# A change to a kernel

A Trainium2 kernel in Tile. Each change is traced through the code before it is run; then its result is given, and at the end why.

## The inputs

From the reference program:

~~~python
D_MODEL = 1024
BATCH = 1
SEQ = 512
DEPTH = 2
N_META = 16
D_CONV = D_MODEL
CONV_WIDTH = 31
D_RWKV = D_MODEL
HEAD_SIZE = 64
N_RWKV_HEADS = D_RWKV // HEAD_SIZE
RANK_W = 64
RANK_A = 64
RANK_G = 128
D_FF = 2816
LN_EPS = 1e-5
GN_EPS = 64e-5
ALPHA = (2 * DEPTH) ** 0.25
BETA = (8 * DEPTH) ** -0.25
RWKV_COLS = 3 * D_RWKV + RANK_W + RANK_A + RANK_G
N_IN = 2 * D_CONV + RWKV_COLS + 2 * D_MODEL
kernel_name = "hybrid_conformer_rwkv7_macaron_deepnorm"
_drawn_inputs = setup_inputs
def setup_inputs(seed: int = 0) -> dict:
    key = jax.random.key(seed)
    ks = iter(jax.random.split(key, 40))
    nrm = lambda shape, s: jax.random.normal(next(ks), shape, jnp.float32) * s
    gain = lambda shape: 1.0 + nrm(shape, 0.02)
    D, F, Ld = D_MODEL, D_FF, DEPTH
    return {
        "x": nrm((BATCH, SEQ, D), 1.0),
        "meta_tokens": nrm((N_META, D), 1.0),
        "ln1_g": gain((Ld, D)), "ln1_b": nrm((Ld, D), 0.02),
        "ffn1_wg": nrm((Ld, D, F), D ** -0.5),
        "ffn1_wu": nrm((Ld, D, F), D ** -0.5),
        "ffn1_wd": nrm((Ld, F, D), F ** -0.5 * BETA),
        "w_in": nrm((Ld, D, N_IN), D ** -0.5),
        "time_mix": jax.random.uniform(next(ks), (Ld, RWKV_COLS), jnp.float32),
        "conv_w": nrm((Ld, CONV_WIDTH, D_CONV), CONV_WIDTH ** -0.5),
        "conv_b": nrm((Ld, D_CONV), 0.02),
        "conv_ln_g": gain((Ld, D_CONV)), "conv_ln_b": nrm((Ld, D_CONV), 0.02),
        "conv_wo": nrm((Ld, D_CONV, D), D_CONV ** -0.5),
        "w0": jax.random.uniform(next(ks), (Ld, D_RWKV), jnp.float32, -6.0, 1.0),
        "w_up": nrm((Ld, RANK_W, D_RWKV), 0.5 * RANK_W ** -0.5),
        "a0": nrm((Ld, D_RWKV), 0.1),
        "a_up": nrm((Ld, RANK_A, D_RWKV), RANK_A ** -0.5),
        "g_up": nrm((Ld, RANK_G, D_RWKV), RANK_G ** -0.5),
        "k_k": 0.85 + nrm((Ld, D_RWKV), 0.02),
        "k_a": gain((Ld, D_RWKV)),
        "r_k": nrm((Ld, N_RWKV_HEADS, HEAD_SIZE), 0.1),
        "lnx_g": gain((Ld, D_RWKV)), "lnx_b": nrm((Ld, D_RWKV), 0.02),
        "rwkv_wo": nrm((Ld, D_RWKV, D), D_RWKV ** -0.5),
        "w_out": nrm((Ld, D, D), D ** -0.5 * BETA),
        "ln2_g": gain((Ld, D)), "ln2_b": nrm((Ld, D), 0.02),
        "ffn2_wg": nrm((Ld, D, F), D ** -0.5),
        "ffn2_wu": nrm((Ld, D, F), D ** -0.5),
        "ffn2_wd": nrm((Ld, F, D), F ** -0.5 * BETA),
        "ln3_g": gain((Ld, D)), "ln3_b": nrm((Ld, D), 0.02),
    }
def setup_inputs(seed=0):
    import zlib
    import numpy as np
    out = dict(_drawn_inputs(seed))
    spreads = {}
    factors = {'conv_b': 8.0,
     'conv_ln_g': 8.0,
     'conv_ln_b': 8.0,
     'w_up': 8.0,
     'a0': 8.0,
     'k_k': 8.0,
     'k_a': 8.0,
     'lnx_g': 8.0,
     'lnx_b': 8.0}
    for name, (base, spread) in spreads.items():
        noise = np.random.default_rng([zlib.crc32(name.encode()), seed]).standard_normal(out[name].shape)
        drawn = base * np.exp(spread * noise) if base else spread * noise
        out[name] = __import__('jax').numpy.asarray(drawn.astype(out[name].dtype))
    for name, factor in factors.items():
        out[name] = (out[name] * factor).astype(out[name].dtype)
    return out
~~~

## The kernel

This version passes the check below. Parts that the changes do not touch are left out, as marked.

~~~python
from contextlib import ExitStack
import concourse.bass as bass
import concourse.tile as tile
from concourse import mybir
from concourse.masks import make_identity
F32 = mybir.dt.float32
F32R = mybir.dt.float32r
AF = mybir.ActivationFunctionType
ALU = mybir.AluOpType
AX = mybir.AxisListType
PSUM = bass.MemoryType.PSUM
DRAM = bass.MemoryType.DRAM
P = 128
D = 1024
KT = D // P
SEQ = 512
NM = 16
T = NM + SEQ
# ... lines 19 to 22 left out
TAPS = 31
HS = 64
C = 64
NCH = SEQ // C
# ... lines 27 to 29 left out
DECAY = 0.6065306597126334
# ... lines 31 to 34 left out
class Trunk:
# ... lines 36 to 45 left out
    def wunit(self, *srcs):
        srcs = [s if isinstance(s, tuple) else (slice(0, P), s) for s in srcs]
        kt = srcs[0][1].shape[1]
        raw = self.wp.tile([P, KT, P], F32, name="w_raw", bufs=WB[0])
        hi = self.wp.tile([P, KT, P], F32R, name="w_hi", bufs=WB[1])
        lo = self.wp.tile([P, KT, P], F32R, name="w_lo", bufs=WB[1])
        for r, src in srcs:
            self.nc.sync.dma_start(out=raw[r, :kt], in_=src)
        self.split(raw[:, :kt], hi[:, :kt], lo[:, :kt])
        return hi, lo
    def halves(self, x, t0, n):
        return x[:, t0:t0 + 2 * n].rearrange("p (h n) -> p h n", h=2)
    def mac(self, pm, w, x, t0, n, nk, wk=0, xk=0, first=True, last=True):
        hi, lo = w
        xh, xl = x
        nc = self.nc
        for k in range(nk):
            for j, (a, b) in enumerate(((hi, xh), (hi, xl), (lo, xh))):
                for h in range(2):
                    s = t0 + h * n
                    nc.tensor.matmul(
                        pm[:, h, :n], a[:, wk + k, :], b[:, xk + k, s:s + n],
                        start=first and k == 0 and j == 0,
                        stop=last and k == nk - 1 and j == 2)
    def setup(self):
        nc, tc, ctx = self.nc, self.tc, self.ctx
        cp = self.cp = ctx.enter_context(tc.tile_pool(name="const", bufs=1))
        self.lp = ctx.enter_context(tc.tile_pool(name="layer", bufs=2))
        self.wp = ctx.enter_context(tc.tile_pool(name="weights", bufs=3))
        self.dp = ctx.enter_context(tc.tile_pool(name="scratch", bufs=1, space=DRAM))
        self.ident = cp.tile([P, P], F32, name="ident")
# ... lines 77 to 79 left out
        self.bones = cp.tile([P, P], F32, name="bones")
# ... lines 81 to 109 left out
    def load_x(self):
        nc, tc = self.nc, self.tc
        with tc.tile_pool(name="xin", bufs=1) as xp, \
                tc.tile_pool(name="xin_ps", bufs=3, space=PSUM) as pp:
# ... lines 114 to 120 left out
            for o in range(KT):
                ps = pp.tile([P, 2, 512], F32, name="ps")
                cs = slice(o * P, (o + 1) * P)
# ... lines 124 to 132 left out
    def layer_vectors(self, l):
        nc, tc, lp = self.nc, self.tc, self.lp
        with tc.tile_pool(name=f"vec{l}", bufs=1) as vp, \
                tc.tile_pool(name=f"vec_ps{l}", bufs=2, space=PSUM) as pp:
# ... lines 137 to 148 left out
            ps = pp.tile([P, 512], F32, name="ps")
# ... lines 150 to 156 left out
            ps = pp.tile([P, 512], F32, name="ps")
# ... lines 158 to 162 left out
            self.nkk = lp.tile([P, KT], F32, name="nkk")
            nc.vector.tensor_scalar_mul(self.nkk, self.v8("k_k"), -1.0)
# ... lines 165 to 170 left out
    def v1(self, name, o):
        i = VECS.index(name) * KT + o
        return self.vec[:, i:i + 1]
    def layer_norm(self, y, ssum, t0, n, gname, bname, pool, psp, dst, silu=False, keep=None):
        nc = self.nc
        for h in range(2):
# ... lines 177 to 180 left out
            sq = pool.tile([P, KT, 264], F32, name="ln_sq", bufs=1)
# ... lines 182 to 209 left out
    def residual(self, y, o, t0, n):
        s = slice(t0, t0 + 2 * n)
        for part in self.x:
            self.nc.vector.scalar_tensor_tensor(
                y[:, o, s], part[:, o, s].bitcast(F32), ALPHA, y[:, o, s],
                op0=ALU.mult, op1=ALU.add)
    def ffn(self, l, which, t0, n, gname, bname, final=False):
# ... lines 217 to 220 left out
        with tc.tile_pool(name=f"ffn{l}{which}", bufs=2) as fp, \
                tc.tile_pool(name=f"ffn_ps{l}{which}", bufs=1, space=PSUM) as pp:
            y = fp.tile([P, KT, T], F32, name="y", bufs=1)
            ssum = fp.tile([P, T], F32, name="ssum", bufs=1)
            for fh in range(2):
                hh = fp.tile([P, FH, T], F32R, name="hh", bufs=1)
                hl = fp.tile([P, FH, T], F32R, name="hl", bufs=1)
                for f in range(FH):
                    fc = fh * FH + f
                    cs = slice(fc * P, (fc + 1) * P)
                    w = self.wunit(wg[:, :, cs])
                    pg = pp.tile([P, 2, 512], F32, name="mm", bufs=3)
                    self.mac(pg, w, self.x, t0, n, KT)
                    w = self.wunit(wu[:, :, cs])
                    pu = pp.tile([P, 2, 512], F32, name="mm", bufs=3)
                    self.mac(pu, w, self.x, t0, n, KT)
                    g = fp.tile([P, T], F32, name="g")
                    gv = self.halves(g, t0, n)
                    nc.scalar.activation(gv, pg[:, :, :n], AF.Silu)
                    nc.vector.tensor_tensor(gv, gv, pu[:, :, :n], op=ALU.mult)
                    s = slice(t0, t0 + 2 * n)
                    self.split(g[:, s], hh[:, f, s], hl[:, f, s])
                for o in range(KT):
                    cs = slice(o * P, (o + 1) * P)
                    pd = pp.tile([P, 2, 512], F32, name="mm", bufs=3)
                    for a, b in ((0, 6), (6, FH)):
                        w = self.wunit(wd[:, fh * FH + a:fh * FH + b, cs])
                        self.mac(pd, w, (hh, hl), t0, n, b - a, xk=a, first=a == 0, last=b == FH)
                    yv = self.halves(y[:, o, :], t0, n)
# ... lines 250 to 252 left out
                    else:
                        nc.vector.scalar_tensor_tensor(yv, pd[:, :, :n], 0.5, yv,
                                                       op0=ALU.mult, op1=ALU.add)
                        self.add_sum(ssum, y, o, t0, n)
            with tc.tile_pool(name=f"ln{l}{which}", bufs=2) as np_:
                class St:
                    def tile(s_, shape, dt, name):
                        return pp.tile(shape, dt, name=name, bufs=2)
                self.layer_norm(y, ssum, t0, n, gname, bname, np_, St(),
                                None if final else self.x)
                if final:
                    self.store(y, t0, n, np_, pp)
    def store(self, y, t0, n, pool, pp):
        nc = self.nc
        for i in range(SEQ // P):
            ps = pp.tile([P, 2, 512], F32, name="mm", bufs=3)
            a = t0 + i * P
            for o in range(KT):
                nc.tensor.transpose(ps[:, o // 4, (o % 4) * P:(o % 4 + 1) * P],
                                    y[:, o, a:a + P], self.ident)
            ot = pool.tile([P, D], F32, name="ot", bufs=2)
            nc.vector.tensor_copy(ot[:, 0:512], ps[:, 0, :])
            nc.scalar.copy(ot[:, 512:1024], ps[:, 1, :])
            nc.sync.dma_start(out=self.out[0, i * P:(i + 1) * P, :], in_=ot)
    def mixer(self, l, last):
        nc, tc = self.nc, self.tc
# ... lines 279 to 307 stand in the diff
    def proj(self, col):
        w = self.wunit(self.w_in[:, :, col * P:(col + 1) * P])
        pm = self.mm()
        self.mac(pm, w, self.x, 0, T // 2, KT)
        return pm
    def tv(self, x):
        return self.halves(x, 0, T // 2)
    def pv(self, pm):
        return pm[:, :, :T // 2]
    def token_mix(self, pm, i, out):
        nc = self.nc
        e = self.e1[self.e1i]
        self.e1i ^= 1
        nc.scalar.activation(self.halves(e, 1, T // 2), self.pv(pm), AF.Copy,
                             scale=self.tm[:, i:i + 1])
        nc.vector.scalar_tensor_tensor(self.tv(out), self.pv(pm), self.omtm[:, i:i + 1],
                                       self.tv(e[:, 0:T]), op0=ALU.mult, op1=ALU.add)
    def tmp(self, name="tmp", bufs=4, dt=F32):
        return self.mp.tile([P, T], dt, name=name, bufs=bufs)
    def mixer_begin(self):
        nc, mp = self.nc, self.mp
        z = self.tmp()
        self.token_mix(self.proj(40), 24, z)
        nc.scalar.activation(z[0:64, :], z[0:64, :], AF.Tanh)
        self.wa = (mp.tile([P, T], F32R, name="wah"), mp.tile([P, T], F32R, name="wal"))
        self.split(z, *self.wa)
        z = self.tmp()
        self.token_mix(self.proj(41), 25, z)
# ... lines 336 to 361 stand in the diff
            if j == 0:
                nc.scalar.activation(acc[:, a:], x, AF.Identity, scale=w,
                                     bias=self.v1("conv_b", ct))
            elif ct in CONV_POOL:
                pr = mp.tile([P, T], F32, name="cprod", bufs=1)
                nc.scalar.activation(pr[:, a:], x, AF.Copy, scale=w)
                nc.gpsimd.tensor_tensor(acc[:, a:], acc[:, a:], pr[:, a:], op=ALU.add)
            else:
# ... lines 370 to 387 stand in the diff
            pm = self.mm()
            r = slice(r0, r0 + 64)
            for j, (a, b) in enumerate(((0, 0), (0, 1), (1, 0))):
                for h in range(2):
                    nc.tensor.matmul(pm[:, h, :T // 2], (hi, lo)[a][r, 0, :],
# ... lines 393 to 398 stand in the diff
        pa = lora(64)
# ... lines 400 to 455 stand in the diff
            nc.tensor.matmul(pn[:, h, :T // 2], rk,
# ... lines 457 to 463 stand in the diff
    def sc(self):
# ... lines 465 to 472 stand in the diff
            for e in range(2):
# ... lines 474 to 481 stand in the diff
                                    .rearrange("a (x g t) -> a x g t", g=2, t=NM),
                                    self.msk0[:, None].to_broadcast([NM, 4, 2, NM]), op=ALU.mult)
            nc.sync.dma_start(out=self.ms0[q, e::2].rearrange("h j t -> j h t"),
                              in_=s0[:, e, :, 1, 0, :])
# ... lines 486 to 524 stand in the diff
        for j in range(31):
            w = 31 - j
            t = mp.tile([96, 256], F32, name="sub", bufs=1)
            tv = t[:L, 0:w * (j + 1)].rearrange("s (t i) -> s t i", t=w)
            nc.vector.tensor_tensor(tv, M[:L, j, j + 1:, None].to_broadcast([L, w, j + 1]),
# ... lines 530 to 659 stand in the diff
        for out, a1, b1, a2, b2 in items:
            m = self.nc.tensor.matmul(out, a1, b1, start=True, stop=False)
            if prev is not None:
                self.nosync(m, prev)
            prev = self.nc.tensor.matmul(out, a2, b2, start=False, stop=True)
            self.nosync(prev, m)
    def group_norm(self, y, np_, m):
        nc, mp = self.nc, self.mp
        g = 4 * m
        yv = y.rearrange("p m h v -> p (m h) v")
        st = mp.tile([P, 16], F32, name="gn_st", bufs=2)
        sq = mp.tile([P, NCH * 4, 32], F32, name="b4", bufs=4)
        sq = sq.rearrange("p a b -> p (a b)").rearrange("p (g v) -> p g v", v=HS)
        sb = st[:np_, :g, None].to_broadcast([np_, g, HS])
        nc.vector.reduce_sum(st[:np_, :g], yv, axis=AX.X)
        nc.vector.tensor_scalar_mul(st[:np_, :g], st[:np_, :g], 1.0 / HS)
        nc.vector.tensor_tensor(yv, yv, sb, op=ALU.subtract)
        nc.scalar.activation(sq[:np_, :g], yv, AF.Square)
        nc.vector.reduce_sum(st[:np_, :g], sq[:np_, :g], axis=AX.X)
        nc.scalar.activation(st[:np_, :g], st[:np_, :g], AF.Sqrt, scale=1.0 / HS,
                             bias=self.eps[:np_, 1:2])
        nc.vector.reciprocal(st[:np_, :g], st[:np_, :g])
        nc.vector.tensor_tensor(yv, yv, sb, op=ALU.mult)
    def post(self, q, Q, ysb, y0):
        nc, mp = self.nc, self.mp
        self.group_norm(ysb, P, NCH // 2)
        if y0 is not None:
            self.group_norm(y0, NM, 1)
        graw = mp.tile([P, 2, P], F32, name="graw", bufs=1)
        ghi = mp.tile([P, 2, P], F32R, name="ghi", bufs=1)
# ... lines 690 to 693 left out
        for p in range(2):
            i = 2 * q + p
            bon = self.tmp("bon", 1)
            yf = self.tmp("yf", 1)
            a = self.t0
            nc.sync.dma_start(out=bon[:, a:], in_=self.bs[i * P:(i + 1) * P, a:])
            for g, (b, e) in enumerate(((a, NM + 2 * P), (NM + 2 * P, T))):
                pt = self.sm("tr")
                if g == 0 and y0 is not None:
                    nc.tensor.transpose(pt[:, 0:NM], y0[:, 0, 2 * p:2 * p + 2, :],
                                        self.ident[:NM, :NM])
                for j in range(2):
                    o = NM + (2 * g + j) * P - b
                    nc.tensor.transpose(pt[:, o:o + P], ysb[:, 2 * g + j, 2 * p:2 * p + 2, :],
                                        self.ident)
                nc.scalar.activation(yf[:, b:e], pt[:, 0:e - b], AF.Identity,
                                     bias=self.v1("lnx_b", i), scale=self.v1("lnx_g", i))
                nc.vector.tensor_tensor(yf[:, b:e], yf[:, b:e], bon[:, b:e], op=ALU.add)
                pg = self.sc()[:, 0, :]
                for j, (w, x) in enumerate(((ghi, 0), (ghi, 1), (glo, 0))):
                    nc.tensor.matmul(pg[:, 0:e - b], w[:, p, :], self.sg[x][:, b:e],
                                     start=j == 0, stop=j == 2)
                nc.vector.tensor_tensor(yf[:, b:e], yf[:, b:e], pg[:, 0:e - b], op=ALU.mult)
            nc.sync.dma_start(out=self.ys[i * P:(i + 1) * P, a:], in_=yf[:, a:])
    def mixer_end(self):
        nc, tc, l = self.nc, self.tc, self.l
        t0, n = self.t0, self.n
        s = slice(t0, t0 + 2 * n)
        with tc.tile_pool(name=f"join{l}", bufs=1) as jp, \
                tc.tile_pool(name=f"join_ps{l}", bufs=1, space=PSUM) as pp:
            big = lambda: jp.tile([P, KT, T], F32, name="big", bufs=2)
            parts = lambda: (jp.tile([P, KT, T], F32R, name="bh", bufs=2),
                             jp.tile([P, KT, T], F32R, name="bl", bufs=2))
            class St:
                def tile(s_, shape, dt, name):
# ... lines 729 to 746 stand in the diff
                        nc.vector.tensor_tensor(gv, gv, po[:, :, :n], op=ALU.mult)
                        nc.vector.tensor_tensor(hv, hv, gv, op=ALU.add)
            yr = parts()
            yrv = self.ys.rearrange("(o p) t -> p o t", p=P)
            for o in range(KT):
                raw = jp.tile([P, T], F32, name="yraw", bufs=2)
# ... lines 753 to 759 stand in the diff
            for o in range(KT):
                nc.sync.dma_start(out=cv[:, o, s], in_=csv[:, o, s])
# ... lines 762 to 768 stand in the diff
            y = big()
            wo = self.d["w_out"][l].rearrange("(k p) c -> p k c", p=P)
            ssum = jp.tile([P, T], F32, name="ssum", bufs=1)
            for o in range(KT):
                w = self.wunit(wo[:, :, o * P:(o + 1) * P])
                po = mm()
                self.mac(po, w, hp, t0, n, KT)
                nc.scalar.copy(self.halves(y[:, o, :], t0, n), po[:, :, :n])
                self.residual(y, o, t0, n)
                self.add_sum(ssum, y, o, t0, n)
            self.layer_norm(y, ssum, t0, n, "ln2_g", "ln2_b", jp, St(), self.x)
# ... lines 780 to 791 left out
_INS = ["x", "meta_tokens", "ln1_g", "ln1_b", "ffn1_wg", "ffn1_wu", "ffn1_wd", "w_in",
        "time_mix", "conv_w", "conv_b", "conv_ln_g", "conv_ln_b", "conv_wo", "w0", "w_up",
        "a0", "a_up", "g_up", "k_k", "k_a", "r_k", "lnx_g", "lnx_b", "rwkv_wo", "w_out",
        "ln2_g", "ln2_b", "ffn2_wg", "ffn2_wu", "ffn2_wd", "ln3_g", "ln3_b"]
def kernel(**inputs):
# ... lines 797 to 801 left out
    for name in _INS:
        a = _np.ascontiguousarray(inputs[name])
        arrays[f"in_{name}_dram"] = a
        aps[name] = nc.dram_tensor(f"in_{name}_dram", a.shape, mybir.dt.from_np(a.dtype),
                                   kind="ExternalInput").ap()
    out = nc.dram_tensor("out_0_dram", (1, SEQ, D), F32, kind="ExternalOutput").ap()
# ... lines 808 to 811 left out
~~~

## The check

Each version is built for the chip and then run in the instruction-level simulator with its race detector on. The run must end, and the outputs must be finite and agree with the reference within bounds. A version can fail by a data race, a semaphore race, a deadlock, NaN or inf, wrong values, a read of memory that it has not written, or a refusal by the build. The simulator fills memory that was never written with NaN and refuses most reads of bytes that still belong to an earlier tile. Tile gives a tile its slot at its first write; tiles of one tag take their slots in the order in which the code first writes them, while other ready work may be reordered; a deadlock over slots is found when the kernel is built.

## Change 1, to the kernel above

~~~diff
--- before.py
+++ after.py
@@ -279,29 +279,46 @@
         self.l, self.last = l, last
         self.t0, self.n = (NM, SEQ // 2) if last else (0, T // 2)
         self.w_in = self.d["w_in"][l].rearrange("(k p) c -> p k c", p=P)
-        self.ys = self.dp.tile([D, T], F32, name=f"yscr{l}")
-        self.bs = self.dp.tile([D, T], F32, name=f"bscr{l}")
-        self.cs = self.dp.tile([D, T], F32, name=f"cscr{l}")
-        self.ms = self.dp.tile([4, NCH * 4, C, C], F32, name=f"mscr{l}")
-        self.ms0 = self.dp.tile([4, 4, NM, NM], F32, name=f"mscr0{l}")
-        self.xs = self.dp.tile([4, 3, NCH * 4, 32, 32], F32, name=f"xscr{l}")
-        self.xs0 = self.dp.tile([4, 4, 32, 32], F32, name=f"xscr0{l}")
+        dram = lambda name, shape: self.dp.tile(shape, F32, name=f"{name}{l}")
+        self.ys = dram("yscr", [D, T])
+        self.cs = dram("cscr", [D, T])
+        self.bs = dram("bscr", [D, T])
+        self.gs = dram("gscr", [2 * D, T])
+        self.ms = dram("mscr", [4, NCH * 4, C, C])
+        self.ms0 = dram("mscr0", [4, 4, NM, NM])
+        self.xs = dram("xscr", [4, 3, NCH * 4, 32, 32])
+        self.xs0 = dram("xscr0", [4, 4, 32, 32])
         with tc.tile_pool(name=f"mix{l}", bufs=1) as mp, \
                 tc.tile_pool(name=f"mix_ps{l}", bufs=1, space=PSUM) as pp:
             self.mp, self.pp = mp, pp
             self.mixer_begin()
-            Q = self.prep(0)
+            fill = []
+            for ct in range(KT):
+                fill += [lambda ct=ct: self.glu_b(ct), lambda ct=ct: self.glu_a(ct)]
+            fill += [lambda o=o: self.gate(o) for o in range(2 * KT)]
+            def filler(n):
+                for _ in range(min(n, len(fill))):
+                    fill.pop(0)()
+            Q = self.prep()
             self.prep_pair(0, 0, Q)
+            filler(2)
+            self.prep_pair(0, 1, Q)
+            self.scores(0, Q)
             for q in range(4):
-                self.prep_pair(q, 1, Q)
-                self.scores(q, Q)
-                self.glu(2 * q), self.glu(2 * q + 1)
                 N = None
                 if q < 3:
-                    N = self.prep(q + 1)
+                    filler(1)
+                    N = self.prep()
                     self.prep_pair(q + 1, 0, N)
-                self.scan(q, Q)
+                    filler(1)
+                else:
+                    filler(4)
+                self.scan(q, Q, filler)
+                if q < 3:
+                    self.prep_pair(q + 1, 1, N)
+                    self.scores(q + 1, N)
                 Q = N
+            filler(len(fill))
         self.mixer_end()
     def mm(self):
         return self.pp.tile([P, 2, 512], F32, name="mm", bufs=2)
@@ -336,26 +353,24 @@
         nc.scalar.activation(z, z, AF.Sigmoid)
         self.sg = (mp.tile([P, T], F32R, name="sgh"), mp.tile([P, T], F32R, name="sgl"))
         self.split(z, *self.sg)
-        self.sb = []
-        for i in range(2):
-            sb = mp.tile([P, NCH, 4, C], F32, name=f"sb{i}")
-            nc.vector.memset(sb[32:64, :, :, 0:32], 0.0)
-            self.sb.append(sb)
+        self.sb = mp.tile([P, NCH, 4, 2 * C], F32, name="sb")
+        nc.vector.memset(self.sb[32:64, :, :, 0:32], 0.0)
         self.u = []
         for i in range(2):
             u = mp.tile([P, TAPS - 1 + T], F32, name=f"u{i}")
             nc.vector.memset(u[:, 0:TAPS - 1], 0.0)
             self.u.append(u)
-    def glu(self, ct):
+    def glu_b(self, ct):
+        pb = self.proj(8 + ct)
+        self.glu_s = self.tmp("glus", 1)
+        self.nc.scalar.activation(self.tv(self.glu_s), self.pv(pb), AF.Sigmoid)
+    def glu_a(self, ct):
         nc, mp = self.nc, self.mp
-        pb = self.proj(8 + ct)
-        s = self.tmp()
-        nc.scalar.activation(self.tv(s), self.pv(pb), AF.Sigmoid)
         pa = self.proj(ct)
         u = self.u[ct % 2]
-        nc.vector.tensor_tensor(self.halves(u, TAPS - 1, T // 2), self.pv(pa), self.tv(s),
-                                op=ALU.mult)
-        a, m = self.t0, T - self.t0
+        nc.vector.tensor_tensor(self.halves(u, TAPS - 1, T // 2), self.pv(pa),
+                                self.tv(self.glu_s), op=ALU.mult)
+        a = self.t0
         acc = mp.tile([P, T], F32, name="cacc", bufs=2)
         for j in range(TAPS):
             w, x = self.cw[:, ct, j:j + 1], u[:, a + j:T + j]
@@ -370,18 +385,24 @@
                 nc.vector.scalar_tensor_tensor(acc[:, a:], x, w, acc[:, a:],
                                                op0=ALU.mult, op1=ALU.add)
         nc.sync.dma_start(out=self.cs[ct * P:(ct + 1) * P, a:], in_=acc[:, a:])
-    def prep(self, q):
+    def gate(self, o):
+        pg = self.proj(50 + o if o < KT else 42 + o - KT)
+        s = self.tmp("glus", 1)
+        self.nc.scalar.activation(self.tv(s), self.pv(pg), AF.Sigmoid)
+        a = self.t0
+        self.nc.sync.dma_start(out=self.gs[o * P:(o + 1) * P, a:], in_=s[:, a:])
+    def prep(self):
         return {"G": [], "FB": [], "v": [],
-                "pc": self.mp.tile([HS, 4, NCH + 1], F32, name="pc", bufs=2)}
+                "pc": self.mp.tile([P, 4, NCH + 1], F32, name="pc", bufs=2)}
     def prep_pair(self, q, p, Q):
-        nc, mp, pp = self.nc, self.mp, self.pp
+        nc, mp = self.nc, self.mp
         pc = Q["pc"]
         i = 2 * q + p
         cs = slice(i * P, (i + 1) * P)
         hi, lo = self.wunit(*((r, self.d[nme][self.l][:, None, cs])
                               for r, nme in ((slice(0, 64), "w_up"), (slice(64, P), "a_up"))))
         G = mp.tile([P, 2, 2, T], F32, name="G", bufs=3)
-        FB = mp.tile([P, 2 * T], F32, name="FB", bufs=3)
+        FB = mp.tile([P, 2 * T], F32, name="FB", bufs=2)
         Q["G"].append(G)
         Q["FB"].append(FB)
         def lora(r0):
@@ -393,6 +414,11 @@
                                      self.wa[b][r, h * (T // 2):(h + 1) * (T // 2)],
                                      start=j == 0, stop=j == 2)
             return pm
+        chunks = lambda x: x[:, NM:].rearrange("p (c t) -> p c t", t=C)
+        kp = self.tmp("kp", 1)
+        self.token_mix(self.proj(16 + 8 + i), 8 + i, kp)
+        sq = self.tmp()
+        nc.scalar.activation(sq, kp, AF.Square, scale=self.v1("k_k", i))
         pw = lora(0)
         cum = self.tmp()
         nc.scalar.activation(self.tv(cum), self.pv(pw), AF.Sigmoid, bias=self.v1("w0", i))
@@ -400,56 +426,65 @@
         a = self.tmp("a", 1)
         nc.scalar.activation(self.tv(a), self.pv(pa), AF.Sigmoid, bias=self.v1("a0", i))
         nc.vector.tensor_tensor_scan(cum, self.smask, cum, 0.0, op0=ALU.mult, op1=ALU.add)
+        tr = self.sm("tr")
+        for j in range(4):
+            nc.tensor.matmul(tr[:, 2 * j:2 * j + 2], sq[:, NM + j * P:NM + (j + 1) * P],
+                             self.bones[:, ::HS], start=True, stop=True)
+        nc.tensor.matmul(tr[0:NM, 8:10], sq[:, 0:NM], self.bones[:, ::HS], start=True, stop=True)
+        rs = mp.tile([P, 10], F32, name="rs", bufs=1)
+        rx = mp.tile([P, 4, 2, HS], F32, name="rx", bufs=1)
+        rx0 = mp.tile([NM, 2, HS], F32, name="rx0", bufs=1)
+        for np_, c0, c1, x in ((P, 0, 8, rx.rearrange("p j h v -> p (j h) v")),
+                               (NM, 8, 10, rx0)):
+            s = rs[0:np_, c0:c1]
+            nc.scalar.activation(s, tr[0:np_, c0:c1], AF.Sqrt)
+            nc.vector.tensor_scalar_max(s, s, 1e-12)
+            nc.vector.reciprocal(s, s)
+            nc.vector.tensor_copy(x, s[:, :, None].to_broadcast([np_, c1 - c0, HS]))
+        pn = self.mm()
+        for j in range(4):
+            nc.tensor.transpose(pn[:, 0, j * P:(j + 1) * P], rx[:, j], self.ident)
+        nc.tensor.transpose(pn[:, 1, 0:NM], rx0, self.ident[:NM, :NM])
+        nk = self.tmp()
+        for o, x, y in ((nk[:, NM:], kp[:, NM:], pn[:, 0, :]),
+                        (nk[:, :NM], kp[:, :NM], pn[:, 1, 0:NM])):
+            nc.vector.scalar_tensor_tensor(o, x, self.nkk[:, i:i + 1], y,
+                                           op0=ALU.mult, op1=ALU.mult)
         pi = mp.tile([P, 1 + NM + NCH * (C + 1)], F32, name="pi", bufs=1)
         nc.vector.memset(pi[:, 0:1], 1.0)
         nc.vector.memset(pi[:, NM + 1::C + 1], 1.0)
         pim = pi[:, NM + 1:].rearrange("p (c t) -> p c t", t=C + 1)
-        cm = cum[:, NM:].rearrange("p (c t) -> p c t", t=C)
         nc.scalar.activation(pi[:, 1:NM + 1], cum[:, 0:NM], AF.Exp, scale=-DECAY)
-        nc.scalar.activation(pim[:, :, 1:], cm, AF.Exp, scale=-DECAY)
+        nc.scalar.activation(pim[:, :, 1:], chunks(cum), AF.Exp, scale=-DECAY)
         pinv = self.tmp("pinv", 1)
         nc.scalar.activation(pinv, cum, AF.Exp, scale=DECAY)
         for h in range(2):
-            nc.vector.tensor_copy(pc[:, 2 * p + h, :], pi[h * HS:(h + 1) * HS, NM::C + 1])
-        kp = self.tmp("kp", 1)
-        self.token_mix(self.proj(16 + 8 + i), 8 + i, kp)
-        sq = self.tmp()
-        nc.scalar.activation(sq, kp, AF.Square, scale=self.v1("k_k", i))
-        pn = self.mm()
-        for h in range(2):
-            nc.tensor.matmul(pn[:, h, :T // 2], self.bones,
-                             sq[:, h * (T // 2):(h + 1) * (T // 2)], start=True, stop=True)
-        rn = self.tmp()
-        nc.scalar.activation(self.tv(rn), self.pv(pn), AF.Sqrt)
-        nc.vector.tensor_scalar_max(rn, rn, 1e-12)
-        nc.vector.reciprocal(rn, rn)
-        nc.vector.scalar_tensor_tensor(rn, kp, self.nkk[:, i:i + 1], rn,
-                                       op0=ALU.mult, op1=ALU.mult)
+            nc.vector.tensor_copy(pc[HS:P, 2 * p + h, :], pi[h * HS:(h + 1) * HS, NM::C + 1])
+        def decayed(out, x, shift):
+            nc.vector.tensor_tensor(out[:, 0:NM], x[:, 0:NM], pi[:, shift:shift + NM],
+                                    op=ALU.mult)
+            nc.vector.tensor_tensor(chunks(out), chunks(x), pim[:, :, shift:shift + C],
+                                    op=ALU.mult)
+        r = self.tmp("r", 1)
+        self.token_mix(self.proj(16 + i), i, r)
         k2 = self.tmp("k2", 1)
         nc.vector.tensor_scalar(k2, a, self.v1("k_a", i), self.omka[:, i:i + 1],
                                 op0=ALU.mult, op1=ALU.add)
         nc.vector.tensor_tensor(k2, kp, k2, op=ALU.mult)
-        nc.vector.scalar_tensor_tensor(a, rn, -1.0, a, op0=ALU.mult, op1=ALU.mult)
-        r = self.tmp("r", 1)
-        self.token_mix(self.proj(16 + i), i, r)
-        def chunked(f, out, x, shift):
-            x0, x1 = x[:, 0:NM], x[:, NM:].rearrange("p (c t) -> p c t", t=C)
-            o0, o1 = out[:, 0:NM], out[:, NM:].rearrange("p (c t) -> p c t", t=C)
-            f(o0, x0, pi[:, shift:shift + NM], op=ALU.mult)
-            f(o1, x1, pim[:, :, shift:shift + C], op=ALU.mult)
-        chunked(nc.vector.tensor_tensor, G[:, 0, 0, :], rn, 0)
-        chunked(nc.vector.tensor_tensor, G[:, 0, 1, :], r, 1)
+        nc.vector.scalar_tensor_tensor(a, nk, -1.0, a, op0=ALU.mult, op1=ALU.mult)
+        decayed(G[:, 1, 0, :], nk, 0)
+        decayed(G[:, 1, 1, :], r, 1)
+        nc.sync.dma_start(out=G[HS:P, 0], in_=G[0:HS, 1])
         fm = FB[:, 2 * NM:].rearrange("p (c f t) -> p c f t", f=2, t=C)
         for f, x in enumerate((k2, a)):
-            xm, im = (t[:, NM:].rearrange("p (c t) -> p c t", t=C) for t in (x, pinv))
             nc.vector.tensor_tensor(FB[:, f * NM:(f + 1) * NM], x[:, :NM], pinv[:, :NM],
                                     op=ALU.mult)
-            nc.vector.tensor_tensor(fm[:, :, f, :], xm, im, op=ALU.mult)
-        nc.sync.dma_start(out=G[0:HS, 1], in_=G[HS:P, 0])
+            nc.vector.tensor_tensor(fm[:, :, f, :], chunks(x), chunks(pinv), op=ALU.mult)
         v = self.tmp("v", 3)
         self.token_mix(self.proj(16 + 16 + i), 16 + i, v)
+        Q["v"].append(v)
         nc.vector.tensor_tensor(r, r, k2, op=ALU.mult)
-        rk = mp.tile([P, P], F32, name="rk", bufs=2)
+        rk = mp.tile([P, P], F32, name="rk", bufs=1)
         nc.vector.tensor_scalar_mul(rk, self.bones, self.v1("r_k", i))
         pn = self.mm()
         for h in range(2):
@@ -457,7 +492,6 @@
                              r[:, h * (T // 2):(h + 1) * (T // 2)], start=True, stop=True)
         bon = self.tmp()
         nc.vector.tensor_tensor(self.tv(bon), self.tv(v), self.pv(pn), op=ALU.mult)
-        Q["v"].append(v)
         nc.sync.dma_start(out=self.bs[i * P:(i + 1) * P, :], in_=bon)
     def sm(self, name):
         return self.pp.tile([P, 512], F32, name=name, bufs=1)
@@ -465,8 +499,15 @@
         return self.pp.tile([P, 2, 512], F32, name="sc", bufs=1)
     def scores(self, q, Q):
         nc, mp = self.nc, self.mp
-        G, FB, SB = Q["G"], Q["FB"], self.sb[q % 2]
-        Q["SB"] = SB
+        G, FB, SB = Q["G"], Q["FB"], self.sb
+        tr = self.sm("tr")
+        for p in range(2):
+            for f in range(2):
+                nc.tensor.transpose(tr[0:NM, f * 256 + p * P:f * 256 + (p + 1) * P],
+                                    FB[p][:, f * NM:(f + 1) * NM], self.ident)
+        kb0 = mp.tile([P, 512], F32, name="gh", bufs=2)[0:NM]
+        nc.scalar.copy(kb0, tr[0:NM, :])
+        Q["kb0"] = kb0.rearrange("p (f h v) -> p f h v", f=2, h=4)
         ps = self.sc()
         p0 = ps[0:NM, :, 0:4 * 2 * NM].rearrange("a e (p f x) -> a e p f x", p=2, f=2)
         for p in range(2):
@@ -474,8 +515,8 @@
                 r = slice(HS * e, HS * e + HS)
                 for f in range(2):
                     nc.tensor.matmul(p0[:, e, p, f, :], FB[p][r, f * NM:(f + 1) * NM],
-                                     G[p][r, 0, :, 0:NM], start=True, stop=True)
-        s0 = Q["s0"] = mp.tile([NM, 2, 2, 2, 2, NM], F32, name="s0", bufs=2)
+                                     G[p][r, 1, :, 0:NM], start=True, stop=True)
+        s0 = Q["s0"] = mp.tile([NM, 2, 2, 2, 2, NM], F32, name="s0", bufs=1)
         for e in range(2):
             nc.vector.tensor_tensor(s0[:, e].rearrange("a p f g t -> a (p f) g t"),
                                     ps[0:NM, e, 0:4 * 2 * NM]
@@ -486,39 +527,41 @@
         for c in range(NCH):
             cs = slice(NM + c * C, NM + (c + 1) * C)
             fs = slice(2 * cs.start, 2 * cs.stop)
+            tr = self.sm("tr")
+            for p in range(2):
+                nc.tensor.transpose(tr[:, p * P:(p + 1) * P], FB[p][:, fs], self.ident)
+            nc.scalar.copy(SB[:, c, :, C:2 * C], tr[:, 0:256].rearrange("p (h v) -> p h v", h=4))
             ps = self.sc()
             for p in range(2):
                 for e in range(2):
                     r = slice(HS * e, HS * e + HS)
                     nc.tensor.matmul(ps[:, e, p * P:(p + 1) * P], FB[p][r, fs],
-                                     G[p][r, 0, :, cs], start=True, stop=True)
+                                     G[p][r, 1, :, cs], start=True, stop=True)
             pv = ps[:, :, 0:2 * P].rearrange("a e (p f t) -> a e p f t", p=2, f=2)
             mt = mp.tile([P, 2, 2, C], F32, name="mt", bufs=2)
             nc.scalar.copy(mt[C:P].rearrange("a p e t -> a e p t"), pv[C:P, :, :, 0, :])
             nc.sync.dma_start(out=self.ms[q, 4 * c:4 * c + 4].rearrange("h j t -> j h t"),
                               in_=mt[C:P].rearrange("a p e t -> a (p e) t"))
-            sv = SB[C:P, c].rearrange("a (p e) t -> a e p t", p=2)
+            sv = SB[C:P, c, :, 0:C].rearrange("a (p e) t -> a e p t", p=2)
             nc.vector.tensor_tensor(sv, pv[C:P, :, :, 1, :],
                                     self.msk[C:P, None, None, 1, :].to_broadcast([C, 2, 2, C]),
                                     op=ALU.mult)
             for p in range(2):
-                nc.vector.tensor_tensor(G[p][C:P, :, :, cs], pv[0:C, :, p],
+                nc.vector.tensor_tensor(G[p][0:C, :, :, cs], pv[0:C, :, p],
                                         self.msk[0:C, None].to_broadcast([C, 2, 2, C]),
                                         op=ALU.mult)
         self.inverse(q, Q)
     def inverse(self, q, Q):
         nc, mp = self.nc, self.mp
         N = NCH * 4
-        SB = Q["SB"]
-        b4 = lambda rows, name: mp.tile([P, N, 32], F32, name="b4", bufs=4)[:rows]
-        M, X = b4(96, "M"), b4(96, "X")
+        SB = self.sb
+        b4 = lambda name: mp.tile([P, N, 32], F32, name="b4", bufs=4)
+        M, X = b4("M"), b4("X")
         nc.vector.memset(M[2 * N:96], 0.0)
         for b in range(2):
             nc.sync.dma_start(out=M[b * N:(b + 1) * N],
                               in_=self.ms[q, :, 32 * b:32 * b + 32, 32 * b:32 * b + 32])
         nc.sync.dma_start(out=M[2 * N:2 * N + 4, 0:NM, 0:NM], in_=self.ms0[q])
-        m21 = b4(32, "m21")
-        nc.sync.dma_start(out=m21, in_=self.ms[q, :, 0:32, 32:64].rearrange("s j t -> j s t"))
         L = 2 * N + 4
         nc.vector.memset(X[:L], 0.0)
         nc.vector.memset(X[:L].rearrange("s t i -> s (t i)")[:, 0::33], 1.0)
@@ -530,130 +573,127 @@
                                     X[:L, j, None, 0:j + 1].to_broadcast([L, w, j + 1]),
                                     op=ALU.mult)
             nc.vector.tensor_tensor(X[:L, j + 1:, 0:j + 1], X[:L, j + 1:, 0:j + 1], tv, op=ALU.add)
-        XT = b4(96, "XT")
+        XT = b4("XT")
         nc.scalar.copy(XT[:L], X[:L].rearrange("s t i -> s i t"))
         nc.sync.dma_start(out=self.xs[q, 0], in_=X[0:N])
         nc.sync.dma_start(out=self.xs[q, 1:3].rearrange("b s i t -> (b s) i t"), in_=XT[0:2 * N])
         nc.sync.dma_start(out=self.xs0[q], in_=XT[2 * N:L])
-        d1 = b4(32, "d1")
-        nc.sync.dma_start(out=d1, in_=self.xs[q, 0].rearrange("s t i -> t s i"))
-        xt0 = Q["xt0"] = mp.tile([NM, 4, NM], F32, name="xt0", bufs=2)
+        d1 = b4("d1")
+        nc.sync.dma_start(out=d1[0:32], in_=self.xs[q, 0].rearrange("s t i -> t s i"))
+        xt0 = Q["xt0"] = mp.tile([NM, 4, NM], F32, name="xt0", bufs=1)
         nc.sync.dma_start(out=xt0, in_=self.xs0[q, :, 0:NM, 0:NM].rearrange("s i t -> i s t"))
-        sv = SB.rearrange("p c h t -> p (c h) t")
+        sv = SB[:, :, :, 0:C].rearrange("p c h t -> p (c h) t")
         for b in range(2):
             nc.sync.dma_start(out=sv[32 * b:32 * b + 32, :, 32 * b:32 * b + 32],
                               in_=self.xs[q, 1 + b].rearrange("s i t -> i s t"))
-        z = b4(64, "z")
+        mz = b4("mz")
+        nc.sync.dma_start(out=mz[0:32], in_=self.ms[q, :, 0:32, 32:64].rearrange("s j t -> j s t"))
         pz = self.sc()
         for g in range(2):
             ps = pz[:, g, :]
             for s in range(16):
                 k = g * 16 + s
-                nc.tensor.matmul(ps[32:64, s * 32:(s + 1) * 32], m21[:, k, :], d1[:, k, :],
+                nc.tensor.matmul(ps[32:64, s * 32:(s + 1) * 32], mz[0:32, k, :], d1[0:32, k, :],
                                  start=True, stop=True)
-            nc.scalar.copy(z[32:64, g * 16:(g + 1) * 16, :],
+            nc.scalar.copy(mz[32:64, g * 16:(g + 1) * 16, :],
                            ps[32:64].rearrange("p (s t) -> p s t", t=32))
         pz = self.sc()
         for g in range(2):
             ps = pz[:, g, :]
             for s in range(16):
                 k = g * 16 + s
-                nc.tensor.matmul(ps[0:32, s * 32:(s + 1) * 32], z[32:64, k, :],
+                nc.tensor.matmul(ps[0:32, s * 32:(s + 1) * 32], mz[32:64, k, :],
                                  sv[32:64, k, 32:64], start=True, stop=True)
             nc.scalar.copy(sv[0:32, g * 16:(g + 1) * 16, 32:64],
                            ps[0:32].rearrange("p (s t) -> p s t", t=32))
-    def scan(self, q, Q):
+    def scan(self, q, Q, filler):
         nc, mp = self.nc, self.mp
-        G, FB, SB, pc = Q["G"], Q["FB"], Q["SB"], Q["pc"]
+        G, SB, pc = Q["G"], self.sb, Q["pc"]
         hc = lambda x: x.rearrange("p (h v) -> p h v", h=4)
-        def new_state(rows=P):
+        def new_state():
             return mp.tile([P, 4, HS], F32, name="sv", bufs=2)
         tr = self.sm("tr")
         for p in range(2):
-            for f in range(2):
-                nc.tensor.transpose(tr[0:NM, f * 256 + p * P:f * 256 + (p + 1) * P],
-                                    FB[p][:, f * NM:(f + 1) * NM], self.ident)
-        kb0 = []
-        for f in range(2):
-            x = mp.tile([P, 4, HS], F32, name="kb", bufs=2)
-            nc.scalar.copy(x[0:NM], hc(tr[0:NM, f * 256:(f + 1) * 256]))
-            kb0.append(x[0:NM])
-        tr = self.sm("tr")
-        for p in range(2):
             nc.tensor.transpose(tr[0:NM, p * P:(p + 1) * P], Q["v"][p][:, 0:NM], self.ident)
-        v0 = mp.tile([P, 4, HS], F32, name="va", bufs=2)[0:NM]
+        m16 = lambda name: mp.tile([NM, 4, HS], F32, name=name, bufs=1)
+        v0 = m16("v0")
         nc.scalar.copy(v0, hc(tr[0:NM, 0:256]))
-        s0, xt0 = Q["s0"], Q["xt0"]
+        s0, xt0, kb0 = Q["s0"], Q["xt0"], Q["kb0"]
         ch = self.sm("ch")
         for h in range(4):
-            nc.tensor.matmul(ch[0:NM, h * HS:(h + 1) * HS], s0[:, h % 2, h // 2, 0, 0, :], v0[:, h, :],
-                             start=True, stop=True)
-        u0 = mp.tile([C, 4, HS], F32, name="us", bufs=2)[0:NM]
+            nc.tensor.matmul(ch[0:NM, h * HS:(h + 1) * HS], s0[:, h % 2, h // 2, 0, 0, :],
+                             v0[:, h, :], start=True, stop=True)
+        u0 = m16("u0")
         nc.scalar.copy(u0, hc(ch[0:NM, 0:256]))
         ch = self.sm("ch")
         for h in range(4):
             nc.tensor.matmul(ch[0:NM, h * HS:(h + 1) * HS], xt0[:, h, :], u0[:, h, :],
                              start=True, stop=True)
-        sa0 = mp.tile([P, 4, HS], F32, name="va", bufs=2)[0:NM]
+        sa0 = m16("sa0")
         nc.scalar.copy(sa0, hc(ch[0:NM, 0:256]))
         ch = self.sm("ch")
-        self.pairs([(ch[0:HS, h * HS:(h + 1) * HS], kb0[0][:, h, :], v0[:, h, :],
-                     kb0[1][:, h, :], sa0[:, h, :]) for h in range(4)])
+        self.pairs([(ch[HS:P, h * HS:(h + 1) * HS], kb0[:, 0, h, :], v0[:, h, :],
+                     kb0[:, 1, h, :], sa0[:, h, :]) for h in range(4)])
         sv = new_state()
-        nc.vector.tensor_tensor(sv[0:HS], hc(ch[0:HS, 0:256]),
-                                pc[:, :, 0:1].to_broadcast([HS, 4, HS]), op=ALU.mult)
+        nc.vector.tensor_tensor(sv[HS:P], hc(ch[HS:P, 0:256]),
+                                pc[HS:P, :, 0:1].to_broadcast([HS, 4, HS]), op=ALU.mult)
         y0 = None
         if not self.last:
-            yy = self.sc()[:, 0, :]
-            self.pairs([(yy[0:NM, h * HS:(h + 1) * HS], s0[:, h % 2, h // 2, 0, 1, :], v0[:, h, :],
+            ch = self.sm("ch")
+            self.pairs([(ch[0:NM, h * HS:(h + 1) * HS], s0[:, h % 2, h // 2, 0, 1, :], v0[:, h, :],
                          s0[:, h % 2, h // 2, 1, 1, :], sa0[:, h, :]) for h in range(4)])
             y0 = mp.tile([NM, 1, 4, HS], F32, name="y0", bufs=1)
-            nc.scalar.copy(y0[:, 0], hc(yy[0:NM, 0:256]))
+            nc.scalar.copy(y0[:, 0], hc(ch[0:NM, 0:256]))
         ysb = mp.tile([P, NCH * 4, 32], F32, name="b4", bufs=4)
         ysb = ysb.rearrange("p a b -> p (a b)").rearrange("p (m h v) -> p m h v", m=4, h=4)
         for c in range(NCH):
             cs = slice(NM + c * C, NM + (c + 1) * C)
-            fs = slice(2 * cs.start, 2 * cs.stop)
+            hs = lambda h, w=C: slice(h * w, (h + 1) * w)
+            gh = mp.tile([P, 512], F32, name="gh", bufs=2)
+            tr = self.sm("tr")
+            for h in range(4):
+                nc.tensor.transpose(tr[0:C, hs(h, P)], G[h // 2][:, h % 2, 0, cs], self.ident)
+            nc.scalar.copy(gh[0:C], tr[0:C])
             tr = self.sm("tr")
             for p in range(2):
-                nc.tensor.transpose(tr[:, p * P:(p + 1) * P], FB[p][:, fs], self.ident)
-                nc.tensor.transpose(tr[0:C, 256 + p * P:256 + (p + 1) * P],
-                                    Q["v"][p][:, cs], self.ident)
-            kb = mp.tile([P, 4, HS], F32, name="kb", bufs=2)
-            va = mp.tile([P, 4, HS], F32, name="va", bufs=2)
-            nc.scalar.copy(kb, hc(tr[:, 0:256]))
-            nc.scalar.copy(va[0:C], hc(tr[0:C, 256:512]))
-            nc.scalar.copy(sv[C:P], hc(tr[0:C, 256:512]))
+                nc.tensor.transpose(tr[0:C, hs(p, P)], Q["v"][p][:, cs], self.ident)
+            nc.scalar.copy(sv[0:C], hc(tr[0:C, 0:256]))
+            ps = self.sc()
+            for h in range(4):
+                nc.tensor.matmul(ps[C:P, 0, hs(h, P)], SB[0:C, c, h, 0:C], gh[0:C, hs(h, P)],
+                                 start=True, stop=True)
+            nc.scalar.copy(gh[C:P], ps[C:P, 0, :])
+            for h in range(4):
+                nc.tensor.matmul(ps[:, 1, hs(h, P)], gh[C:P, hs(h, P)], SB[C:P, c, h, :],
+                                 start=True, stop=True)
+            z = ps[:, 1, :].rearrange("p (h f t) -> p h f t", h=4, f=2)
+            ls = mp.tile([P, 4, HS], F32, name="ls", bufs=2)
+            if c + 1 < NCH:
+                nc.vector.tensor_tensor(ls[0:C], z[0:C, :, 1, :], SB[0:C, c, :, C:2 * C],
+                                        op=ALU.add)
+                nc.vector.tensor_tensor(ls[C:P], z[C:P, :, 1, :],
+                                        self.ident[C:P, None, C:P].to_broadcast([C, 4, C]),
+                                        op=ALU.add)
+            for p in range(2):
+                g = G[p][:, :, 1, cs]
+                nc.vector.tensor_tensor(g, z[:, 2 * p:2 * p + 2, 0, :], g, op=ALU.add)
             ch = self.sm("ch")
-            for h in range(4):
-                nc.tensor.matmul(ch[0:C, h * HS:(h + 1) * HS], G[h // 2][:, h % 2, 0, cs], sv[:, h, :],
-                                 start=True, stop=True)
-            us = mp.tile([C, 4, HS], F32, name="us", bufs=2)
-            nc.scalar.copy(us, hc(ch[0:C, 0:256]))
-            ch = self.sm("ch")
-            for h in range(4):
-                nc.tensor.matmul(ch[C:P, h * HS:(h + 1) * HS], SB[0:C, c, h, :], us[:, h, :],
-                                 start=True, stop=True)
-            nc.scalar.copy(va[C:P], hc(ch[C:P, 0:256]))
             nsv = None
             if c + 1 < NCH:
-                ch = self.sm("ch")
                 for h in range(4):
-                    nc.tensor.matmul(ch[0:HS, h * HS:(h + 1) * HS], kb[:, h, :], va[:, h, :],
+                    nc.tensor.matmul(ch[HS:P, hs(h)], ls[:, h, :], sv[:, h, :],
                                      start=True, stop=True)
                 nsv = new_state()
-                nc.vector.tensor_tensor(nsv[0:HS], hc(ch[0:HS, 0:256]), sv[0:HS], op=ALU.add)
-                nc.vector.tensor_tensor(nsv[0:HS], nsv[0:HS],
-                                        pc[:, :, c + 1:c + 2].to_broadcast([HS, 4, HS]),
+                nc.vector.tensor_tensor(nsv[HS:P], hc(ch[HS:P, 0:256]),
+                                        pc[HS:P, :, c + 1:c + 2].to_broadcast([HS, 4, HS]),
                                         op=ALU.mult)
             ro = C * (c % 2)
-            if c % 2 == 0:
-                yy = self.sc()[:, 0, :]
-            self.pairs([(yy[ro:ro + C, h * HS:(h + 1) * HS], G[h // 2][:, h % 2, 1, cs], sv[:, h, :],
-                         SB[C:P, c, h, :], va[C:P, h, :]) for h in range(4)])
-            if c % 2 == 1:
-                nc.scalar.copy(ysb[:, c // 2], hc(yy[:, 0:256]))
+            for h in range(4):
+                nc.tensor.matmul(ch[ro:ro + C, 256 + h * HS:256 + (h + 1) * HS],
+                                 G[h // 2][:, h % 2, 1, cs], sv[:, h, :], start=True, stop=True)
+            nc.scalar.copy(ysb[ro:ro + C, c // 2], hc(ch[ro:ro + C, 256:512]))
             sv = nsv
+            filler(1)
         self.post(q, Q, ysb, y0)
     def pairs(self, items):
         prev = None
@@ -729,18 +769,15 @@
                     return pp.tile(shape, dt, name=name, bufs=2)
             def mm():
                 return pp.tile([P, 2, 512], F32, name="mm", bufs=3)
-            def gated(col, wname, x, h, first):
+            def gated(g0, wname, x, h, first):
                 wo = self.d[wname][l].rearrange("(k p) c -> p k c", p=P)
                 for o in range(KT):
-                    w = self.wunit(self.w_in[:, :, (col + o) * P:(col + o + 1) * P])
-                    pg = mm()
-                    self.mac(pg, w, self.x, t0, n, KT)
+                    g = jp.tile([P, T], F32, name="g", bufs=3)
+                    nc.sync.dma_start(out=g[:, s], in_=self.gs[(g0 + o) * P:(g0 + o + 1) * P, s])
                     w = self.wunit(wo[:, :, o * P:(o + 1) * P])
                     po = mm()
                     self.mac(po, w, x, t0, n, KT)
-                    g = jp.tile([P, T], F32, name="g", bufs=2)
                     gv, hv = self.halves(g, t0, n), self.halves(h[:, o, :], t0, n)
-                    nc.scalar.activation(gv, pg[:, :, :n], AF.Sigmoid)
                     if first:
                         nc.vector.tensor_tensor(hv, gv, po[:, :, :n], op=ALU.mult)
                     else:
@@ -753,7 +790,7 @@
                 nc.sync.dma_start(out=raw[:, s], in_=yrv[:, o, s])
                 self.split(raw[:, s], yr[0][:, o, s], yr[1][:, o, s])
             h = big()
-            gated(50, "rwkv_wo", yr, h, True)
+            gated(0, "rwkv_wo", yr, h, True)
             cv = big()
             ssum = jp.tile([P, T], F32, name="ssum", bufs=1)
             csv = self.cs.rearrange("(o p) t -> p o t", p=P)
@@ -762,7 +799,7 @@
                 self.add_sum(ssum, cv, o, t0, n)
             yc = parts()
             self.layer_norm(cv, ssum, t0, n, "conv_ln_g", "conv_ln_b", jp, St(), yc, silu=True)
-            gated(42, "conv_wo", yc, h, False)
+            gated(KT, "conv_wo", yc, h, False)
             hp = parts()
             for o in range(KT):
                 self.split(h[:, o, s], hp[0][:, o, s], hp[1][:, o, s])
~~~

### Trace

**Step 1. Diff in order.**
- `mixer`: DRAM scratch through a lambda, new `gs` [2D, T]; glu and gates go into a `fill` list; `prep_pair(q + 1, 1)` and `scores(q + 1)` follow `scan(q)`.
- `mixer_begin`: one `sb` [P, 8, 4, 128] replaces two of width 64.
- `glu` splits into `glu_b`/`glu_a`, tag `glus` (1 buffer); `gate` is new.
- `prep_pair`: `FB` 3 to 2, `rk` 2 to 1, norm through `tr`, `rs`, `rx`, `rx0`; `pc` and `G` swap partition halves.
- `scores`: transposes of `FB` move in; `kb0` in tag `gh`; `s0` drops to 1.
- `inverse`: `mz` merges `m21` and `z`; `xt0` drops to 1.
- `scan`: chunk transition matrices `gh`, `ls`; output and state share `ch`.
- `gated` reads `gs`.

**Step 2. Filler.** `fill` holds 16 glu entries and 16 gates. Before q=0 two are popped (ct=0); at q=0 `filler(1)` pops `glu_b(1)`, and after `prep_pair(1, 0)` the next pops `glu_a(1)`. Can another tile take `glus` between them? Only `glu_b` and `gate` use the tag, and all gates stand after all glu entries. So `self.glu_s` is intact. `filler(len(fill))` would drain any remainder before `mixer_end`.

**Step 3. Gates.** `50 + o if o < KT else 42 + o - KT` puts columns 50..57 in rows 0..7 and 42..49 in rows 8..15. The reads are `gated(0, "rwkv_wo"...)` and `gated(KT, "conv_wo"...)`, which match. The writer covers `s[:, a:]`; the reader takes `s` = 0:528 or, in the last layer, 16:528 with a=16. Every byte is written.

**Step 4. Slots across q.** `G` has 3: pairs 0,1 of q and pair 0 of q+1. Pair 1 of q+1 is written after `scan(q)`, which frees the first. `v` behaves alike. `FB` has 2: its last reader is now `scores(q)`, which precedes `prep_pair(q + 1, 0)`. `sb`, `s0`, `xt0` are rewritten only by `scores(q + 1)`, after `scan(q)`. For q=3 there is no N. `kb0` holds one `gh` slot into `scan`; chunk 0 takes the other, and chunk 1 needs kb0's, whose last read is the first `self.pairs` before the loop. No cycle.

**Step 5. `b4`, four slots.** M=0, X=1, XT=2, d1=3, mz=0 after M's last read in the 31-step loop. `ysb`=1 once X has been stored; the `sq` tiles take 2 and 3. The next M and X take slots that earlier `b4` tiles have freed. `mz[0:32]` is DMA-written, `mz[32:64]` copied from `ps[32:64]` before the second matmul set reads it. This closes.

**Step 6. Weight slots.** In `prep_pair` the LoRA pair `hi, lo` is made, then `self.proj(16 + 8 + i)` makes another unit, then `lora(0)` and `lora(64)` read the first. With one buffer of `w_hi` this would deadlock; with two it cannot. `WB` is in omitted lines, so the count is unseen, while one wunit between is all that two slots must absorb.

**Step 7. Norm.** `tr[:, 2j:2j+2]` has lhsT `sq[:, 16+128j:...]` [128,128] and rhs `bones[:, ::HS]` [128,2], giving per-token sums for two heads; the old use of `bones` for a per-channel head sum implies a block matrix. j=3 ends at column 528. The 16 meta tokens fill `tr[0:NM, 8:10]`. Each `rs` region is written before max and reciprocal. `rx[:, j]` transposes to (head, channel) by time; `pn[:, 0, :]` covers 16:528 and `pn[:, 1, 0:NM]` covers 0:16, so `nk` is complete. One PSUM input per instruction, as the Trainium skill's PSUM page requires.

**Step 8. `G` halves.** `decayed` fills `G[:, 1, 0/1]` over all 528 columns. The DMA copies `G[0:HS, 1]` (head 0) to `G[HS:P, 0]`; head 1 already lies in `G[HS:P, 1]`. `scores` reads `G[p][r, 1, :, cs]` for both heads, then masks into `G[p][0:C, :, :, cs]`, overwriting head 0 only after that chunk's matmuls and the DMA; Tile tracks these. Rows 0:64 pair with v, 64:128 with state, as `sv[0:C]` and `sv[HS:P]` do. Is `G[0:HS, 0, :, 0:NM]` read unwritten? `scan` reads only `cs`, starting at 16.

**Step 9. `sb`.** Columns 64:128 receive the FB transposes: rows 0:64 k, rows 64:128 a. Rows 64:128 columns 0:64 receive masked scores; rows 0:64 the inverse, with zeros at [32:64, 0:32]. Later writes to columns 0:64 (blocks 0:32/0:32, 32:64/32:64, 0:32/32:64) never touch the zeros. `p c h t -> p (c h) t` merges because 512 = 4·128.

**Step 10. Scan algebra.** `gh[0:C]` is Ĝᵀ, `ps[C:P, 0]` is W = XĜᵀ, and `ps[:, 1]` is Wᵀ[M | B]. Then `G1 + WᵀM` gives the output and `[K; I] + WᵀB` the state. The old code formed Ĝᵀ[v;S], then X, then added Mᵀ·sa and Bᵀ·sa: the same product regrouped. `ident[C:P, None, C:P]` is the 64-identity at the state rows. The multiplication by `pc[HS:P, :, c + 1]` remains. Magnitudes reach about e^38.8 through `pinv`, as before; fp32 holds them.

**Step 11. Chunk trips.** c=0: `ro`=0, columns 256:512 of `ch`; c=3: `ro`=64, `ysb[64:128, 1]`; c=7: no `ls` write, no state, `ysb[64:128, 3]`. `ls` at c=7 is requested but neither written nor read, so it takes no slot. In `ch` all chunk matmuls contract 128 rows. In `ps`, bank 0 comes from rows 0:64 and bank 1 from rows 64:128: is that two row tiles in one bank, against the skill's collision rule? The banks differ, so no. The DVE read of `ch[HS:P, 0:256]` beside a PE write at `ro`=64 shares a bank within one tile, and Tile serializes it. Every group closes with its own start, so cleared bits lose nothing.

**Step 12. Space.** PSUM stays mm 4 + sc 2 + tr 1 + ch 1 = 8 banks. SBUF in mix gains glus 2112, rx 2048, rx0 512, rs 40, gh 4096, ls 2048, v0/u0/sa0 3072, and loses FB 4224, s0 1024, xt0 256, rk 512, kb/va/us 6144: about +1.8 KiB. `WB` and the constants are unseen, so the total cannot be formed.

**Step 13. Weighing.** No printed line shows a fault. Residual risks are the SBUF total and `WB`, both decided outside the print. The riskiest access is the reuse of the single `sb` across q, closed by `self.scores(q + 1, N)` standing after `self.scan(q, Q, filler)`. The forecast is a pass.

Verdict before the run: it passes the check (chance of passing: 79 in 100).

### Result

The version deadlocked.

~~~text
DeadlockException: Deadlock detected!
Tile graw_10574 (needed by I-10577, InstDMACopy from kernel.py::731) is waiting for a slot of tag 'graw' (without tag= or offset=, a tile's tag is its name) of pool 'mix0' (bufs=1); all of that tag's slots are held by graw_8732.
Tile ghi_8733 (needed by I-8736, InstTensorCopy from kernel.py::44) is waiting for a slot of tag 'ghi' (without tag= or offset=, a tile's tag is its name) of pool 'mix0' (bufs=1); all of that tag's slots are held by ghi_6831.
Tile bon_6861 (needed by I-6863, InstDMACopy from kernel.py::739) is waiting for a slot of tag 'bon' (without tag= or offset=, a tile's tag is its name) of pool 'mix0' (bufs=1); all of that tag's slots are held by bon_6836.
Tile pi_7644 (needed by I-7645, InstMemset from kernel.py::454) is waiting for a slot of tag 'pi' (without tag= or offset=, a tile's tag is its name) of pool 'mix0' (bufs=1); all of that tag's slots are held by pi_7000.
Tile u0_5778 (needed by I-5779, InstTensorCopy from kernel.py::627) is waiting for a slot of tag 'u0' (without tag= or offset=, a tile's tag is its name) of pool 'mix0' (bufs=1); all of that tag's slots are held by u0_4302.
Tile rk_7783 (needed by I-7784, InstTensorScalarPtr from kernel.py::488) is waiting for a slot of tag 'rk' (without tag= or offset=, a tile's tag is its name) of pool 'mix0' (bufs=1); all of that tag's slots are held by rk_7139.
Tile tr_6033 (needed by I-6034, InstMatmult from kernel.py::655) is waiting for a slot of tag 'tr' (without tag= or offset=, a tile's tag is its name) of pool 'mix_ps0' (bufs=1); all of that tag's slots are held by tr_5912.
Tile w_raw_7540 (needed by I-7543, InstDMACopy from kernel.py::53) is waiting for a slot of tag 'w_raw' (without tag= or offset=, a tile's tag is its name) of pool 'weights' (bufs=2); all of that tag's slots are held by w_raw_7472, w_raw_7530.
[cut]
~~~

## Trying a fix

The message, cut at its end, has Tile u0_5778, requested by the scalar copy after u0 = m16("u0") in scan, waiting for u0_4302 in a one-buffer tag of pool mix0. These are not two scans' tiles. mixer_begin names its convolution buffers f"u{i}", so self.u[0] also has tag u0. That tile is written by the memset and serves glu_a for every even ct. Only ct = 0, and at most a few more fillers, precede the first scan; the even ones left run inside and after it. self.u[0] therefore cannot be released before the scan that needs its slot, while later tr, ghi, bon and pi tiles queue behind. The change's m16("u0") sets this off. The repair gives that tile another tag. Tag sa0 serves without new space: u0's only readers are the matmuls whose result is copied into sa0. No second clash of this kind is printed.

~~~diff
--- before.py
+++ after.py
@@ -624,5 +624,5 @@
             nc.tensor.matmul(ch[0:NM, h * HS:(h + 1) * HS], s0[:, h % 2, h // 2, 0, 0, :],
                              v0[:, h, :], start=True, stop=True)
-        u0 = m16("u0")
+        u0 = m16("sa0")
         nc.scalar.copy(u0, hc(ch[0:NM, 0:256]))
         ch = self.sm("ch")
~~~

The scan no longer asks for the convolution buffer's slot. In tag sa0, u0 is written first, read by the xt0 matmuls, then released before sa0 is written from ch; the next scan's u0 waits only for the finished pairs. No byte of SBUF is added. What remains is a second fault hidden by this one: the weight slots under the reordered LoRA unit, or a numeric slip in the regrouped scan. The traced dependencies favour a pass. Chance of passing: 77 in 100.

The patched version passed the check.

The pass confirms that taking `m16("u0")` out of the convolution buffer's tag clears the deadlock; it was not run on a chip. The patch cures the fault. Its price is a shared slot: a scan's `sa0` is written only after the matmuls that read its `u0`, which the data already demand, and the next scan's `u0` follows the last reads of `sa0`. Renaming `f"u{i}"` in `mixer_begin` would also separate the tags.

## Why change 1 failed

The rule that decides the case stands in the message: without `tag=` or `offset=`, a tile's tag is its name, so a formatted name counts once it is expanded. The starting kernel also made its convolution buffers with `f"u{i}"`, but its scan wrote `u0` into a tile named `us`, so the Python variable `u0` never became a tag.

The last user of the contested buffer is `glu_a(6)`, which is popped after `prep_pair(2, 0)`. That call stands behind `prep_pair(1, 1)`, whose fourth `G` needs a slot that `scan(0)` has yet to free.

On a chip. The build stops while the instructions are being ordered, so no program exists and nothing reaches a chip.

The trace in hindsight. No step checked new names against existing tags. Step 1 omits `v0`, `u0` and `sa0`; step 12 counts "v0/u0/sa0 3072" as if all three were fresh tags. The unchanged context line `name=f"u{i}"` beside `m16("u0")` showed the collision before the run.

Step 4 ends "No cycle", which is false: it followed `G`, `v`, `FB`, `sb`, `s0`, `xt0` and `kb0` only. Step 2 had the filler order in hand and asked only about `glus`, not how long `self.u` stays live.

The items listed in step 12 net 1768 bytes per partition. In the failing version `u0` cost nothing more, since its 1024 bytes fit the 2232-byte slot, and in the patched version it shares the slot of `sa0`; either way the growth of the listed items is 744 bytes, so step 12's "about +1.8 KiB" is false. Step 13's "No printed line shows a fault" is false, since both names are printed, and its ranking of `sb` as the riskiest reuse fell with it.

To carry over. When a change adds a named tile to a pool, expand every formatted name already in that pool and compare tags. If one matches a long-lived tile, find that tile's last use and check whether it stands behind the new tile's work.
